# A change to a kernel

A Trainium2 kernel in Tile for eight cores. Each change is traced through the code before it is run; then its result is given, and at the end why.

## The inputs

From the reference program:

~~~python
D_MODEL = 1024
BATCH = 1
SEQ = 1024
DEPTH = 1
CHUNK = 64
EPS = 1e-6
D_FF = 2816
S5_WIDTH = D_MODEL
S5_GROUP = 16
S5_GROUPS = S5_WIDTH // S5_GROUP
S5_STATE = 64
D_INNER = 2 * D_MODEL
SSD_HEADDIM = 64
SSD_HEADS = D_INNER // SSD_HEADDIM
SSD_GROUPS = 8
SSD_HPG = SSD_HEADS // SSD_GROUPS
SSD_STATE = 128
CONV_K = 4
CONV_DIM = D_INNER + 2 * SSD_GROUPS * SSD_STATE
N_BRANCH = 2
IN_SPLITS = (S5_WIDTH, D_INNER, CONV_DIM, SSD_HEADS, N_BRANCH * D_MODEL)
D_IN = S5_WIDTH + D_INNER + CONV_DIM + SSD_HEADS + N_BRANCH * D_MODEL
kernel_name = "hybrid_s5_ssd_gated_macaron"
~~~

The reference program's inputs, by name, type and shape, before any split over the cores:

~~~text
x: bfloat16 [1, 1024, 1024]
ffn1_norm: bfloat16 [1, 1024]
ffn1_w_gate: bfloat16 [1, 1024, 2816]
ffn1_w_up: bfloat16 [1, 1024, 2816]
ffn1_w_down: bfloat16 [1, 2816, 1024]
mix_norm: bfloat16 [1, 1024]
w_in: bfloat16 [1, 1024, 9248]
conv_w: bfloat16 [1, 4, 4096]
conv_b: bfloat16 [1, 4096]
s5_A_re: bfloat16 [1, 64, 64]
s5_A_im: bfloat16 [1, 64, 64]
s5_log_dt: bfloat16 [1, 64]
s5_B_re: bfloat16 [1, 64, 64, 16]
s5_B_im: bfloat16 [1, 64, 64, 16]
s5_C_re: bfloat16 [1, 64, 16, 64]
s5_C_im: bfloat16 [1, 64, 16, 64]
s5_D: bfloat16 [1, 1024]
s5_w_glu: bfloat16 [1, 1024, 1024]
s5_b_glu: bfloat16 [1, 1024]
ssd_A_log: bfloat16 [1, 32]
ssd_dt_bias: bfloat16 [1, 32]
ssd_D: bfloat16 [1, 32]
ssd_norm: bfloat16 [1, 2048]
w_proj_s5: bfloat16 [1, 1024, 1024]
w_proj_ssd: bfloat16 [1, 2048, 1024]
b_gate: bfloat16 [1, 2048]
w_out: bfloat16 [1, 1024, 1024]
ffn2_norm: bfloat16 [1, 1024]
ffn2_w_gate: bfloat16 [1, 1024, 2816]
ffn2_w_up: bfloat16 [1, 1024, 2816]
ffn2_w_down: bfloat16 [1, 2816, 1024]
final_norm: bfloat16 [1024]
~~~

## The kernel

This version passes the check below. Parts that the changes do not touch are left out, as marked.

~~~python
import ml_dtypes
import numpy as np
import concourse.tile as tile
import concourse.bass as bass
from concourse import mybir
BF = mybir.dt.bfloat16
F32 = mybir.dt.float32
ACT = mybir.ActivationFunctionType
ALU = mybir.AluOpType
ALL = [list(range(8))]
W8 = ("core_a", "core_b", "hbm")
D = 1024
FF = 2816
EPS = 1e-6
MAGIC = 12582912.0
TWO_PI = 6.283185
def input_shard_spec():
    return {
        "ffn1_w_gate": (None, None, W8),
        "ffn1_w_up": (None, None, W8),
        "s5_A_re": (None, W8, None),
        "s5_A_im": (None, W8, None),
        "s5_log_dt": (None, W8),
        "s5_B_re": (None, W8, None, None),
        "s5_B_im": (None, W8, None, None),
        "s5_C_re": (None, W8, None, None),
        "s5_C_im": (None, W8, None, None),
        "s5_D": (None, W8),
        "ssd_D": (None, W8),
    }
def _consts():
    k = np.arange(128)
    ident = np.eye(128)
    tri = (k[:, None] <= k[None, :]).astype(np.float32)
    upper = (k[:, None] > k[None, :]).astype(np.float32)
    packed = np.concatenate([ident, tri, upper], axis=1).astype(ml_dtypes.bfloat16)
    kvec = np.repeat(np.arange(9)[None], 128, 0)
    cvec = np.repeat(np.arange(128)[None], 128, 0)
    g2 = np.stack([(k // 64 == 0), (k // 64 == 1)], 1)
    par = np.stack([((k // 16) % 2 == 0), ((k // 16) % 2 == 1)], 1)
    packf = np.concatenate([kvec, cvec, g2, par, tri], axis=1).astype(np.float32)
    return packed, packf
def kernel(tc: tile.TileContext, ins: dict, outs: list) -> None:
    nc = tc.nc
    pid = nc.partition_id()
# ... lines 46 to 48 left out
    win = ins["w_in"]
# ... lines 50 to 56 left out
    with sb_cm as sb, wp_cm as wp, wk_cm as wk, pa_cm as pa, pb_cm as pb, pt_cm as pt:
        def psA(name="psA", dtype=F32, n=512):
            return pa.tile([128, n], dtype, name=name, tag="A")
        def psS(name="psS", dtype=F32, n=512):
            return pa.tile([128, n], dtype, name=name, tag="S")
        def psT(name="psT", dtype=BF, n=1024):
            return pt.tile([128, n], dtype, name=name, tag="T")
        def psB(name="psB", n=512):
            return pb.tile([128, n], F32, name=name, tag="B")
        ea = ea_cm.__enter__()
        cb = sb.tile([128, 384], BF, name="cb")
        nc.scalar.dma_start(out=cb[:], in_=cb_d[:, :])
        n1rows = ea.tile([8, 128], BF, name="n1rows")
        nc.scalar.dma_start(out=n1rows[:], in_=ins["ffn1_norm"][0, :].rearrange("(k p) -> k p", p=128))
        def wraw(name):
            return wp.tile([128, 4096], BF, name=name, tag="w")
        junk = sb.tile([1, 1], F32, name="junk", bufs=1)
        hold = [None]
        def hold_loads(cc):
            with tc.issue_after(cc.last_trigger.ins):
                hold[0] = nc.gpsimd.memset(junk[:], 0.0).ins
        def held(dma):
            if hold[0] is not None:
                tc.add_manual_dep(dma.ins, hold[0].name, mybir.DependencyInfo(mybir.DependencyClass.Sync, mybir.DependencyReason.DATA), reason="loads behind the exchange")
        xa = []
        for b in range(8):
            if b % 4 == 0:
                xt4 = wraw("xa")
            xa.append(xt4[:, 1024 * (b % 4):1024 * (b % 4) + 1024])
            nc.sync.dma_start(out=xa[b], in_=ins["x"][0, 128 * b:128 * b + 128, :])
            if b == 1:
                G1 = wraw("G1")[:, 0:2816].rearrange("p (k c) -> p k c", k=8)
                nc.sync.dma_start(out=G1, in_=ins["ffn1_w_gate"][0].rearrange("(k p) c -> p k c", p=128))
            if b == 3:
                U1 = wraw("U1")[:, 0:2816].rearrange("p (k c) -> p k c", k=8)
                nc.sync.dma_start(out=U1, in_=ins["ffn1_w_up"][0].rearrange("(k p) c -> p k c", p=128))
        raw = ea.tile([128, 3, 4], BF, name="raw")
# ... lines 94 to 99 left out
        braw = ea.tile([128, 2, 4, 16], BF, name="braw")
        nc.sync.dma_start(out=braw[:, 0], in_=ins["s5_B_re"][0].rearrange("(q g) n m -> (g n) q m", g=2))
        nc.sync.dma_start(out=braw[:, 1], in_=ins["s5_B_im"][0].rearrange("(q g) n m -> (g n) q m", g=2))
        craw = ea.tile([128, 2, 64], BF, name="craw")
        nc.sync.dma_start(out=craw[:, 0], in_=ins["s5_C_re"][0].rearrange("g m n -> (g m) n"))
        nc.sync.dma_start(out=craw[:, 1], in_=ins["s5_C_im"][0].rearrange("g m n -> (g m) n"))
        cf = sb.tile([128, cf_np.shape[1]], F32, name="cf")
        nc.sync.dma_start(out=cf[:], in_=cf_d[:, :])
        kvec, cvec, g2m, parm, trif = cf[:, 0:9], cf[:, 9:137], cf[:, 137:139], cf[:, 139:141], cf[:, 141:269]
        ident, tri, upper = cb[:, 0:128], cb[:, 128:256], cb[:, 256:384]
        wdt = sb.tile([128, 8, 32], BF, name="wdt")
        nc.sync.dma_start(out=wdt[:], in_=win[0, :, 7168:7200].rearrange("(k p) c -> p k c", p=128))
        dtb = sb.tile([1, 32], BF, name="dtb")
        nc.sync.dma_start(out=dtb[:], in_=ins["ssd_dt_bias"][:, :])
        alog = sb.tile([128, 32], BF, name="alog")
        nc.sync.dma_start(out=alog[:], in_=ins["ssd_A_log"][0, :].partition_broadcast(128))
        dh = sb.tile([128, 4], BF, name="dh")
        nc.sync.dma_start(out=dh[:], in_=ins["ssd_D"][0, :].partition_broadcast(128))
        n1c = sb.tile([128, 8], F32, name="n1c")
# ... lines 119 to 121 left out
        v, g_ = nc.vector, nc.gpsimd
        mhalf = sb.tile([128, 1], F32, name="mhalf")
        nc.vector.memset(mhalf[:], -0.5)
        ones_f = sb.tile([128, 128], F32, name="ones_f")
        nc.vector.memset(ones_f[:], 1.0)
        ones_row = sb.tile([1, 128], BF, name="ones_row")
        nc.vector.memset(ones_row[:], 1.0)
        def rms_scale(src, n, name, sq):
            ss = sb.tile([128, 1], F32, name=name + "_ss")
            nc.scalar.activation(sq, src, ACT.Square, accum_out=ss[:])
            ms = sb.tile([128, 1], F32, name=name + "_ms")
            nc.vector.tensor_scalar(ms[:], ss[:], 1.0 / n, EPS, ALU.mult, ALU.add)
            r = sb.tile([128, 1], F32, name=name + "_r")
            nc.gpsimd.tensor_tensor(r[:], ms[:], mhalf[:], ALU.pow)
            return r
# ... lines 137 to 151 left out
        def norm_T(src, xb16, scale, name):
            jk = wk.tile([128, 512], BF, name=name + "_jk", tag="h", bufs=1)
            ss = sb.tile([128, 2], F32, name=name + "_ss")
            for h in range(2):
                hs = slice(512 * h, 512 * h + 512)
                nc.scalar.activation(jk[:], src[:, hs], ACT.Square, scale=D ** -0.5, accum_out=ss[:, h:h + 1])
            ms = sb.tile([128, 1], F32, name=name + "_ms")
            nc.vector.tensor_scalar(ms[:], ss[:, 0:1], ss[:, 1:2], EPS, ALU.add, ALU.add)
            r = sb.tile([128, 1], F32, name=name + "_r")
            nc.gpsimd.tensor_tensor(r[:], ms[:], mhalf[:], ALU.pow)
            dg = sb.tile([128, 128], BF, name=name + "_dg")
            nc.vector.tensor_scalar(dg[:], ident, r[:], None, ALU.mult)
            hT = sb.tile([128, 8, 128], BF, name=name + "_hT")
            ps = [psA(name + "_p"), psS(name + "_p")]
            for b in range(2):
                for k in range(4):
                    self_last[0] = nc.tensor.matmul(ps[b][:, 128 * k:128 * k + 128], xb16[:, 512 * b + 128 * k:512 * b + 128 * k + 128], dg[:], start=True, stop=True)
                view = ps[b][:].rearrange("p (k t) -> p k t", t=128)
                if b == 0:
                    nc.vector.tensor_tensor(hT[:, 0:4, :], view, scale[:, 0:4].unsqueeze(2).to_broadcast([128, 4, 128]), ALU.mult)
                else:
                    for k in range(4):
                        nc.scalar.activation(hT[:, 4 + k, :], view[:, k, :], ACT.Copy, scale=scale[:, 4 + k:5 + k])
            return hT
        def wtile(src, name):
            t = wp.tile([128, 4096], BF, name=name, tag="w")
            k, c = src.shape[1], src.shape[2]
            v = t[:, 0:k * c].rearrange("p (k c) -> p k c", k=k)
            held(nc.sync.dma_start(out=v, in_=src))
            return v
        def wcols(w2d, lo, n, name):
            return wtile(w2d[:, lo:lo + n].rearrange("(k p) c -> p k c", p=128), name)
        def wrows(w2d, lo, n, name):
            return wtile(w2d[lo:lo + n, :].rearrange("(k p) c -> p k c", p=128), name)
        def ffn(hT, pre, xres, xout):
            wg, wu, wd = ins[pre + "_w_gate"][0], ins[pre + "_w_up"][0], ins[pre + "_w_down"][0]
            acc = [psB(pre + "_acc") for h in range(2)]
            lo = 0
            while lo < FF:
                n = min(512, FF - lo)
                nf = n // 128
                G = wcols(wg, lo, n, pre + "_G")
                U = wcols(wu, lo, n, pre + "_U")
                Dn = wrows(wd, lo, n, pre + "_D")
                pg, pu = psA("pg"), psS("pu")
                for w, p in ((G, pg), (U, pu)):
                    for f in range(nf):
                        for k in range(8):
                            nc.tensor.matmul(p[:, f * 128:(f + 1) * 128], w[:, k, f * 128:(f + 1) * 128], hT[:, k, :], start=k == 0, stop=k == 7)
                sg = wk.tile([128, 512], BF, name="sg", tag="sg")
                nc.scalar.activation(sg[:, 0:n], pg[:, 0:n], ACT.Silu)
                a = wk.tile([128, 512], BF, name="a", tag="a", bufs=2)
                nc.vector.tensor_tensor(a[:, 0:n], pu[:, 0:n], sg[:, 0:n], ALU.mult)
                for f, h in ([(f, h) for f in range(nf) for h in range(2)] if lo + n < FF else [(f, h) for h in range(2) for f in range(nf)]):
                        nc.tensor.matmul(acc[h][:], a[:, f * 128:(f + 1) * 128], Dn[:, f, h * 512:(h + 1) * 512],
                                         start=(lo == 0 and f == 0), stop=(lo + n == FF and f == nf - 1))
                lo += n
            for h in range(2):
                hs = slice(512 * h, 512 * h + 512)
                nc.vector.scalar_tensor_tensor(xout[:, hs], acc[h][:], 0.5, xres[:, hs], ALU.mult, ALU.add)
        h1 = ea.tile([128, 8, 8, 128], BF, name="h1")
        ss1 = ea.tile([128, 8], F32, name="ss1")
        r1 = ea.tile([128, 8], F32, name="r1")
        for b in range(8):
            bs = slice(b, b + 1)
            xn = ea.tile([128, D], BF, name="xn", bufs=2)
            if b == 0:
                v.scalar_tensor_tensor(xn[:], xa[b], 1.0, xa[b], ALU.mult, ALU.mult, accum_out=ss1[:, bs])
            else:
                nc.scalar.activation(xn[:], xa[b], ACT.Square, accum_out=ss1[:, bs])
            nc.vector.tensor_scalar(ss1[:, bs], ss1[:, bs], 1.0 / D, EPS, ALU.mult, ALU.add)
            nc.gpsimd.tensor_tensor(r1[:, bs], ss1[:, bs], mhalf[:], ALU.pow)
            nc.vector.tensor_scalar(xn[:], xa[b], r1[:, bs], None, ALU.mult)
            p = psT("pxn")
            for k in range(8):
                nc.tensor.transpose(p[:, k * 128:(k + 1) * 128], xn[:, k * 128:(k + 1) * 128], ident)
            pvw = p[:].rearrange("p (k t) -> p k t", t=128)
            lastv = nc.vector.tensor_tensor(h1[:, 0:5, b, :], pvw[:, 0:5, :], n1c[:, 0:5].unsqueeze(2).to_broadcast([128, 5, 128]), ALU.mult)
            for k in range(5, 8):
                lasta = nc.scalar.activation(h1[:, k, b, :], pvw[:, k, :], ACT.Copy, scale=n1c[:, k:k + 1])
        with tc.issue_after(lastv.ins), tc.issue_after(lasta.ins):
            cdup = ea.tile([128, 2, 2, 64], BF, name="cdup")
# ... lines 234 to 236 left out
            cl = ea.tile([128, 2, 128], F32, name="cl")
# ... lines 238 to 242 left out
        xb = ea.tile([128, D], BF, name="xb")
        wd1 = ins["ffn1_w_down"][0].rearrange("(r q) c -> q r c", q=352)
        wdt_ = []
        wz = []
        def down_tile(i):
            j, rr = divmod(i, 2)
            m = 128 if j < 2 else 96
            dv = wraw("wd1")[:].rearrange("p (k c) -> p k c", k=4)
            held(nc.sync.dma_start(out=dv[0:m], in_=wd1[128 * j:128 * j + m, 4 * rr:4 * rr + 4, :]))
            wdt_.append(dv)
        def down_loads(j):
            if j == 0:
                down_tile(4)
                down_tile(5)
                held(nc.sync.dma_start(out=xb[:], in_=ins["x"][0, bass.ds(pid * 128, 128), :]))
            elif j == 1:
                for c in range(2):
                    wz.append(wcols(win[0], 1024 + 512 * c, 512, "wz"))
            else:
                for c in range(2, 4):
                    wz.append(wcols(win[0], 1024 + 512 * c, 512, "wz"))
        for i in range(4):
            down_tile(i)
        rows = ea.tile([128, 128], BF, name="rows")
# ... lines 267 to 281 left out
        for j in range(3):
            m = 128 if j < 2 else 96
            act = ea.tile([128, 8, 128], BF, name="act", bufs=2)
            nt = 2 if j == 0 else 4
            for s in range(0, 8, nt):
                n = nt * 128
                pg, pu = psA("pg"), psS("pu")
                for w, p in ((G1, pg), (U1, pu)):
                    for k in range(8):
                        nc.tensor.matmul(p[0:m, 0:n], w[:, k, 128 * j:128 * j + m], h1[:, k, s:s + nt, :].rearrange("p b t -> p (b t)"), start=k == 0, stop=k == 7)
                sg = wk.tile([128, 512], BF, name="sg", tag="sg")
                nc.scalar.activation(sg[0:m, 0:n], pg[0:m, 0:n], ACT.Silu)
                nc.vector.tensor_tensor(act[0:m, s:s + nt, :].rearrange("p b t -> p (b t)"), pu[0:m, 0:n], sg[0:m, 0:n], ALU.mult)
            rc = ea.tile([128, 8, 128], BF, name="arecv%d" % j)
            with tc.collective(replica_groups=ALL, shared_outs=[rc[0:m]], sems=1) as cc:
                inc = cc.remote_dma_broadcast_einops(rc[0:m], act[0:m], remote_sem=cc.sems[0], rearrange="R p S t -> S p R t")
                cc.wait_inc(cc.sems[0], inc, acquire=[rc[0:m]])
                hold_loads(cc)
            arecv.append(rc)
            down_loads(j)
        with tc.issue_after(lastv.ins), tc.issue_after(lasta.ins):
            prm = ea.tile([128, 3, 4], F32, name="prm")
            nc.vector.tensor_copy(prm[:], raw[:])
            lr, li = prm[:, 0, :], prm[:, 1, :]
            dts = ea.tile([128, 4], F32, name="dts")
            aneg = sb.tile([128, 32], F32, name="aneg")
            nc.scalar.activation(aneg[:], alog[:], ACT.Exp)
            nc.scalar.activation(dts[:], prm[:, 2, :], ACT.Exp)
            xx = ea.tile([128, 4], F32, name="xx")
            nc.vector.tensor_tensor(xx[:], lr, dts[:], ALU.mult)
            mag = ea.tile([128, 9, 4], F32, name="mag")
            kq = kvec.unsqueeze(2).to_broadcast([128, 9, 4])
            nc.vector.tensor_tensor(mag[:], kq, xx[:].unsqueeze(1).to_broadcast([128, 9, 4]), ALU.mult)
            nc.scalar.activation(mag[:], mag[:], ACT.Exp)
            def reduce_turns(t, tmp):
                nc.vector.tensor_scalar(tmp, t, MAGIC, None, ALU.add)
                nc.vector.tensor_scalar(tmp, tmp, MAGIC, None, ALU.subtract)
                nc.vector.tensor_tensor(t, t, tmp, ALU.subtract)
            f1 = ea.tile([128, 4], F32, name="f1")
            f1t = ea.tile([128, 4], F32, name="f1t")
# ... lines 322 to 324 left out
            ang = ea.tile([128, 19, 4], F32, name="ang")
            angt = ea.tile([128, 19, 4], F32, name="angt")
# ... lines 327 to 330 left out
            f8 = ea.tile([128, 4], F32, name="f8")
            nc.vector.tensor_copy(f8[:], ang[:, 8, :])
            rotS = sb.tile([128, 4, 128], F32, name="rotS")
            rotC = sb.tile([128, 4, 128], F32, name="rotC")
            rott = ea.tile([128, 4, 128], F32, name="rott", tag="t1")
# ... lines 336 to 339 left out
            xt2 = ea.tile([128, 4], F32, name="xt2")
            nc.scalar.activation(xt2[:], xx[:], ACT.Tanh, scale=0.5)
            sc = ea.tile([128, 19, 4], F32, name="sc")
# ... lines 343 to 345 left out
            AI = ea.tile([128, 9, 4], F32, name="AI")
            AR = ea.tile([128, 9, 4], F32, name="AR")
            NAI = ea.tile([128, 9, 4], F32, name="NAI")
# ... lines 349 to 351 left out
            rho = sb.tile([128, 4, 128], F32, name="rho")
            nc.vector.tensor_copy(rho[:], mag[:, 8, :].unsqueeze(2).to_broadcast([128, 4, 128]))
            nc.vector.memset(rho[:, :, 0:1], 0.0)
            sm = ea.tile([128, 8, 4], F32, name="sm")
            em, om, am, den, nr, ni, cr, ci = (sm[:, i, :] for i in range(8))
            tmp4 = ea.tile([128, 4], F32, name="tmp4")
# ... lines 358 to 377 left out
            bbar = ea.tile([128, 2, 4, 16], F32, name="bbar")
            bt = ea.tile([128, 4, 16], F32, name="bt")
# ... lines 380 to 386 left out
            bm = ea.tile([128, 2, 4, 2, 16], F32, name="bm")
            for g in range(2):
                v.tensor_scalar(bm[:, :, :, g, :].rearrange("p a q m -> p (a q) m"), bbar[:].rearrange("p a q m -> p (a q) m"), g2m[:, g:g + 1], None, ALU.mult)
            bmb = ea.tile([128, 2, 4, 32], BF, name="bmb")
            v.tensor_copy(bmb[:], bm[:].rearrange("p a q g m -> p a q (g m)"))
            big = [128, 9, 4, 32]
            bk = lambda a: a.unsqueeze(3).to_broadcast(big)
            cq = lambda i: cl[:, i].rearrange("p (q m) -> p q m", m=32).unsqueeze(1).to_broadcast(big)
            CA = sb.tile([128, 2, 9, 4, 32], BF, name="CA")
            t1 = ea.tile(big, F32, name="t1")
            t2 = ea.tile(big, F32, name="t2", bufs=2)
# ... lines 398 to 400 left out
            t3 = ea.tile(big, F32, name="t3", tag="t1")
            t4 = ea.tile(big, F32, name="t4", tag="t2", bufs=2)
# ... lines 403 to 405 left out
            X = ea.tile([128, 2, 8, 4, 32], BF, name="X")
# ... lines 407 to 409 left out
            for i, (s0, s1) in enumerate(((AR, NAI), (AI, AR))):
                t5 = ea.tile(big, F32, name="t5", tag="t1")
                t6 = ea.tile(big, F32, name="t6", tag="t2", bufs=2)
# ... lines 413 to 415 left out
            vec = sb.tile([128, 128], F32, name="vec")
# ... lines 417 to 420 left out
            bgluh = sb.tile([128, 8], F32, name="bgluh")
            nc.vector.tensor_scalar(bgluh[:], bglu, 0.5, None, ALU.mult)
            Ddiag = sb.tile([128, 128], BF, name="Ddiag")
            v.tensor_scalar(Ddiag[:], ident, vec[:, 48:49], None, ALU.mult)
            cwd = sb.tile([128, 4, 4, 128], BF, name="cwd")
# ... lines 426 to 429 left out
            DI = sb.tile([128, 4, 128], BF, name="DI")
            dhf = sb.tile([128, 4], F32, name="dhf")
# ... lines 432 to 434 left out
        x1 = sb.tile([128, D], F32, name="x1")
# ... lines 436 to 441 left out
        xbf = sb.tile([128, D], BF, name="xbf")
        for h in range(2):
            hs = slice(512 * h, 512 * h + 512)
            v.scalar_tensor_tensor(x1[:, hs], acc1[h][:], 0.5, xb[:, hs], ALU.mult, ALU.add)
            v.tensor_copy(xbf[:, hs], x1[:, hs])
        def wdyn(t, off, base, n):
            view = t[:, off:off + 8 * n].rearrange("p (k c) -> p k c", k=8)
            held(nc.sync.dma_start(out=view, in_=win[0, :, bass.ds(base + pid * n, n)].rearrange("(k p) c -> p k c", p=128)))
            return view
# ... lines 451 to 453 left out
        hT = norm_T(x1, xbf, nmc, "nm")
        with tc.issue_after(self_last[0].ins):
            Bp = sb.tile([128, 2, 8, 128], BF, name="Bp")
# ... lines 457 to 461 left out
            Kbd = sb.tile([128, 8, 128], BF, name="Kbd")
# ... lines 463 to 471 left out
        mi_cm = tc.sbuf_pool(name="mi", bufs=1, reuse_waits="tile")
        mi = mi_cm.__enter__()
        hall = mi.tile([128, 8, 8, 128], BF, name="hall")
# ... lines 475 to 478 left out
        dtf = sb.tile([128, 32], F32, name="dtf")
        nc.scalar.activation(dtf[:], pd[:], ACT.Softplus)
        dts_send = sb.tile([128, 8, 8], F32, name="dts_send")
        v.tensor_copy(dts_send[:, :, 0:4], dtf[:].rearrange("p (s h) -> p s h", h=4))
        v.scalar_tensor_tensor(dts_send[:, :, 4:8], dtf[:].rearrange("p (s h) -> p s h", h=4), -1.0, aneg[:].rearrange("p (s h) -> p s h", h=4), ALU.mult, ALU.mult)
        dtr = sb.tile([128, 8, 8], F32, name="dtr")
        with tc.collective(replica_groups=ALL, shared_outs=[hall[:], dtr[:]], sems=2) as cc:
            n0 = cc.remote_dma_broadcast_einops(hall[:], hT[:], remote_sem=cc.sems[0], repeat="R p k t -> S p R k t")
            n1 = cc.remote_dma_broadcast_einops(dtr[:], dts_send[:], remote_sem=cc.sems[1], rearrange="R p S f -> S p R f")
            cc.wait_inc(cc.sems[0], n0, acquire=[hall[:]])
            cc.wait_inc(cc.sems[1], n1, acquire=[dtr[:]])
            hold_loads(cc)
        bg = sb.tile([1, 2048], BF, name="bg", tag="yall")
        nc.scalar.dma_start(out=bg[:], in_=ins["b_gate"][:, :])
        zs = sb.tile([128, 2048], BF, name="zs")
        gt = sb.tile([128, 2048], BF, name="gt")
# ... lines 495 to 500 left out
        for c in range(4):
            w = wcols(win[0], 7200 + 512 * c, 512, "wgt")
            p = psA("pgt")[:]
            for k in range(8):
                nc.tensor.matmul(p, hT[:, k, :], w[:, k, :], start=k == 0, stop=False)
            nc.tensor.matmul(p, ones_row[:], bg[:, 512 * c:512 * c + 512], start=False, stop=True)
            th = wk.tile([128, 512], BF, name="th", tag="sg")
            nc.scalar.activation(th[:], p, ACT.Tanh, scale=0.5)
            v.tensor_scalar(gt[:, 512 * c:512 * c + 512], th[:], 0.5, 0.5, ALU.mult, ALU.add)
        def proj(w, lo, s):
            p = psA("pp")
            for k in range(8):
                nc.tensor.matmul(p[:].rearrange("p (r t) -> p r t", t=128), w[:, k, lo:lo + 128], hall[:, 4 * s:4 * s + 4, k, :], start=k == 0, stop=k == 7)
            return p
        uT = mi.tile([128, 1024], BF, name="uT")
# ... lines 516 to 520 left out
        s5t = lambda name, tag: mi.tile([128, 2, 4, 128], F32, name=name, tag=tag)
# ... lines 522 to 538 left out
        S = mi.tile([128, 2, 4, 129], BF, name="S")
# ... lines 540 to 550 left out
        pre = mi.tile([128, 4, 3 + 1024], BF, name="pre")
        v.memset(pre[:, :, 0:3], 0.0)
        post = mi.tile([128, 4, 1024], BF, name="post")
        def xbc(s):
            for b, (w, lo) in enumerate(((wx_, 0), (wx_, 128), (wB_, 0), (wC_, 0))):
                p = proj(w, lo, s)
                v.tensor_copy(pre[:, b, 3 + 512 * s:515 + 512 * s], p[:])
                p = psB("pcv")
                for t in range(4):
                    nc.tensor.matmul(p[:], cwd[:, b, t, :], pre[:, b, 512 * s + t:512 * s + t + 512], start=t == 0, stop=t == 3)
                nc.scalar.activation(post[:, b, 512 * s:512 * s + 512], p[:], ACT.Silu, bias=vec[:, 65 + b:66 + b])
        xbc(0)
        dA = mi.tile([128, 32], F32, name="dA")
        v.tensor_copy(dA[:].rearrange("p (r h) -> p r h", h=4), dtr[:, :, 4:8])
        dhi = mi.tile([128, 32], BF, name="dhi")
# ... lines 566 to 569 left out
        acum = mi.tile([128, 64], F32, name="acum")
        v.tensor_copy(acum[:], pq[:])
        ex = mi.tile([128, 3, 32], F32, name="ex")
# ... lines 573 to 575 left out
        dtw = mi.tile([128, 8, 4], F32, name="dtw")
        v.tensor_tensor(dtw[:], dtr[:, :, 0:4], ex[:, 0, :].rearrange("p (r h) -> p r h", h=4), ALU.mult)
        Eall = mi.tile([128, 8, 4, 128], BF, name="Eall")
        for c in range(8):
            rh = wk.tile([128, 4, 128], BF, name="rh", tag="a", bufs=2)
# ... lines 581 to 584 left out
        ysend = mi.tile([128, 8, 256], BF, name="ysend")
        hst = mi.tile([128, 256], F32, name="hst")
# ... lines 587 to 589 left out
        def ssd(c):
            cs = slice(128 * c, 128 * c + 128)
            px = psT("pxt")
            for b in range(3):
                nc.tensor.transpose(px[:, 128 * b:128 * b + 128], post[:, b, cs], ident)
            xt = wk.tile([128, 256], BF, name="xt")
            nc.scalar.copy(xt[:], px[:, 0:256])
            Bt = wk.tile([128, 128], BF, name="Bt")
            nc.scalar.copy(Bt[:], px[:, 256:384])
            xdt = wk.tile([128, 256], BF, name="xdt")
            h4 = lambda a: a.rearrange("p (h d) -> p h d", h=4)
            bc = lambda a: a.unsqueeze(2).to_broadcast([128, 4, 64])
            v.tensor_tensor(h4(xdt[:]), h4(px[:, 0:256]), bc(dtr[:, c, 0:4]), ALU.mult)
            xw = wk.tile([128, 256], BF, name="xw")
            g_.tensor_tensor(h4(xw[:]), h4(xt[:]), bc(dtw[:, c, :]), ALU.mult)
            pcb = psT("pcb", F32, 128)
            nc.tensor.matmul(pcb[:], post[:, 2, cs], post[:, 3, cs], start=True, stop=True)
            cbm = wk.tile([128, 128], BF, name="cbm")
            v.tensor_tensor(cbm[:], pcb[:], tri, ALU.mult)
            wT = wk.tile([128, 4, 128], BF, name="wT", tag="wT", bufs=2)
            v.tensor_tensor(wT[:], Eall[:, c], cbm[:].unsqueeze(1).to_broadcast([128, 4, 128]), ALU.mult)
            pyd = psS("pyd")
            for h in range(4):
                hs = slice(64 * h, 64 * h + 64)
                nc.tensor.matmul(pyd[:, hs], wT[:, h, :], xdt[:, hs], start=True, stop=False)
                nc.tensor.matmul(pyd[:, hs], DI[:, h, :], xt[:, hs], start=False, stop=True)
            if c == 0:
                nc.scalar.copy(ysend[:, c, :], pyd[:, 0:256])
            else:
                nc.tensor.matmul(pyd[:, 256:512], post[:, 3, cs], prevs[c - 1][:], start=True, stop=True)
                yd = wk.tile([128, 256], F32, name="yd")
                nc.scalar.copy(yd[:], pyd[:, 0:256])
                yo = wk.tile([128, 256], F32, name="yo")
                v.tensor_tensor(h4(yo[:]), h4(pyd[:, 256:512]), bc(ex[:, 1, 4 * c:4 * c + 4]), ALU.mult)
                g_.tensor_tensor(ysend[:, c, :], yo[:], yd[:], ALU.add)
            if c < 7:
                pst = psS("pst", n=256)
                nc.tensor.matmul(pst[:], Bt[:], xw[:], start=True, stop=True)
                if c == 0:
                    v.tensor_copy(hst[:], pst[:])
                else:
                    v.tensor_tensor(h4(hst[:]), h4(hst[:]), bc(ex[:, 2, 4 * c:4 * c + 4]), ALU.mult)
                    v.tensor_tensor(hst[:], hst[:], pst[:], ALU.add)
                prev = prevs[c] = wk.tile([128, 256], BF, name="prev")
                nc.scalar.copy(prev[:], hst[:])
# ... lines 635 to 637 left out
        gsend = mi.tile([128, 8, 128], BF, name="gsend")
        ut = uT[:].rearrange("p (c t) -> p t c", t=8)
        gs = gsend[:].rearrange("p r (c t) -> p t (r c)", t=8)
        for hf in range(2):
            py = psB("py")[:]
            o3 = py.rearrange("p (t c) -> p t c", t=4)
            nc.tensor.matmul(o3, Ddiag[:], ut[:, 4 * hf:4 * hf + 4, :], start=True, stop=False, skip_group_check=True)
            for d in range(4 * hf + 4):
                t0 = max(d, 4 * hf)
                nc.tensor.matmul(o3[:, t0 - 4 * hf:4, :], Kbd[:, d, :], ut[:, t0 - d:4 * hf + 4 - d, :], start=False, stop=False, skip_group_check=True)
            for t in range(4):
                for i in range(2):
                    for q in range(4):
                        nc.tensor.matmul(o3[32 * q:32 * q + 32, t, :], CA[:, i, 4 * hf + t + 1, q, :], S[:, i, q, 0:128],
                                         start=False, stop=(t == 3 and i == 1), skip_group_check=True)
            nc.scalar.activation(gs[:, 4 * hf:4 * hf + 4, :], o3, ACT.Gelu_apprx_tanh)
        gT = sb.tile([128, 8, 128], BF, name="gT")
        with tc.collective(replica_groups=ALL, shared_outs=[gT[:]], sems=1) as cc:
            n0 = cc.remote_dma_broadcast_einops(gT[:], gsend[:], remote_sem=cc.sems[0], rearrange="R p S t -> S p R t")
            cc.wait_inc(cc.sems[0], n0, acquire=[gT[:]])
        for c in range(4, 8):
            ssd(c)
        yall = sb.tile([128, 8, 256], BF, name="yall", tag="yall")
        with tc.collective(replica_groups=ALL, shared_outs=[yall[:]], sems=1) as cc:
            n0 = cc.remote_dma_broadcast_einops(yall[:], ysend[:], remote_sem=cc.sems[0], rearrange="R p S t -> S p R t")
            cc.wait_inc(cc.sems[0], n0, acquire=[yall[:]])
        mi_cm.__exit__(None, None, None)
        la_cm = tc.sbuf_pool(name="la", bufs=1, reuse_waits="tile")
        la = la_cm.__enter__()
        gl = la.tile([128, 8, 128], BF, name="gl")
        for c in range(2):
# ... lines 669 to 673 left out
            th = wk.tile([128, 4, 128], BF, name="thg", tag="sg")
# ... lines 675 to 678 left out
        m_s5 = la.tile([128, D], F32, name="m_s5")
# ... lines 680 to 685 left out
        yz = la.tile([128, 2048], BF, name="yz")
        v.tensor_tensor(yz[:], yall[:].rearrange("p a b -> p (a b)"), zs[:], ALU.mult)
        yjk = la.tile([128, 2048], BF, name="yjk")
        rs = rms_scale(yz[:], 2048, "ns", yjk[:])
        yT = la.tile([128, 16, 128], BF, name="yT")
# ... lines 691 to 698 left out
        m2_ = la.tile([128, D], F32, name="m2_")
        mrg = la.tile([128, D], BF, name="mrg")
        mT = la.tile([128, 8, 128], BF, name="mT")
# ... lines 702 to 713 left out
        x2 = x1
        x2b = la.tile([128, D], BF, name="x2b")
# ... lines 716 to 719 left out
        h2T = norm_T(x2, x2b, n2c, "n2")
        x3 = x1
        ffn(h2T, "ffn2", x2[:], x3)
        fin = la.tile([128, D], BF, name="fin")
        nc.scalar.dma_start(out=fin[:], in_=ins["final_norm"][:].partition_broadcast(128))
        ob = la.tile([128, D], BF, name="ob")
        ssf = sb.tile([128, 2], F32, name="ssf")
        xf = la.tile([128, D], F32, name="xf")
        for h in range(2):
            hs = slice(512 * h, 512 * h + 512)
            nc.scalar.activation(ob[:, hs], x3[:, hs], ACT.Square, scale=D ** -0.5, accum_out=ssf[:, h:h + 1])
            v.tensor_tensor(xf[:, hs], x3[:, hs], fin[:, hs], ALU.mult)
        msf = sb.tile([128, 1], F32, name="msf")
        v.tensor_scalar(msf[:], ssf[:, 0:1], ssf[:, 1:2], EPS, ALU.add, ALU.add)
        rf = sb.tile([128, 1], F32, name="rf")
        g_.tensor_tensor(rf[:], msf[:], mhalf[:], ALU.pow)
        v.tensor_scalar(ob[:, 0:640], xf[:, 0:640], rf[:], None, ALU.mult)
        nc.scalar.activation(ob[:, 640:1024], xf[:, 640:1024], ACT.Copy, scale=rf[:])
        oall = la.tile([128, 8, D], BF, name="oall")
        with tc.collective(replica_groups=ALL, shared_outs=[oall[:]], sems=1) as cc:
            n0 = cc.remote_dma_broadcast_einops(oall[:], ob[:], remote_sem=cc.sems[0], repeat="R p t -> S p R t")
            cc.wait_inc(cc.sems[0], n0, acquire=[oall[:]])
        nc.sync.dma_start(out=outs[0][0].rearrange("(r p) d -> p r d", p=128), in_=oall[:])
        la_cm.__exit__(None, None, None)
~~~

## The check

Each version is built for the chip and then run in the instruction-level simulator with its race detector on. The run must end, and the outputs must be finite and agree with the reference within bounds. A version can fail by a data race, a semaphore race, a deadlock, NaN or inf, wrong values, a read of memory that it has not written, or a refusal by the build. The simulator fills memory that was never written with NaN and refuses most reads of bytes that still belong to an earlier tile. Tile gives a tile its slot at its first write; tiles of one tag take their slots in the order in which the code first writes them, while other ready work may be reordered; a deadlock over slots is found when the kernel is built.

## Change 1, to the kernel above

~~~diff
--- before.py
+++ after.py
@@ -3,6 +3,7 @@
 import concourse.tile as tile
 import concourse.bass as bass
 from concourse import mybir
+from concourse.replica_groups import get_dma_mask_from_physical, logical_to_physical_core_id
 BF = mybir.dt.bfloat16
 F32 = mybir.dt.float32
 ACT = mybir.ActivationFunctionType
@@ -16,6 +17,7 @@
 TWO_PI = 6.283185
 def input_shard_spec():
     return {
+        "x": (None, W8, None),
         "ffn1_w_gate": (None, None, W8),
         "ffn1_w_up": (None, None, W8),
         "s5_A_re": (None, W8, None),
@@ -78,18 +80,12 @@
         def held(dma):
             if hold[0] is not None:
                 tc.add_manual_dep(dma.ins, hold[0].name, mybir.DependencyInfo(mybir.DependencyClass.Sync, mybir.DependencyReason.DATA), reason="loads behind the exchange")
-        xa = []
-        for b in range(8):
-            if b % 4 == 0:
-                xt4 = wraw("xa")
-            xa.append(xt4[:, 1024 * (b % 4):1024 * (b % 4) + 1024])
-            nc.sync.dma_start(out=xa[b], in_=ins["x"][0, 128 * b:128 * b + 128, :])
-            if b == 1:
-                G1 = wraw("G1")[:, 0:2816].rearrange("p (k c) -> p k c", k=8)
-                nc.sync.dma_start(out=G1, in_=ins["ffn1_w_gate"][0].rearrange("(k p) c -> p k c", p=128))
-            if b == 3:
-                U1 = wraw("U1")[:, 0:2816].rearrange("p (k c) -> p k c", k=8)
-                nc.sync.dma_start(out=U1, in_=ins["ffn1_w_up"][0].rearrange("(k p) c -> p k c", p=128))
+        xb = ea.tile([128, D], BF, name="xb")
+        nc.sync.dma_start(out=xb[:], in_=ins["x"][0])
+        G1 = wraw("G1")[:, 0:2816].rearrange("p (k c) -> p k c", k=8)
+        nc.sync.dma_start(out=G1, in_=ins["ffn1_w_gate"][0].rearrange("(k p) c -> p k c", p=128))
+        U1 = wraw("U1")[:, 0:2816].rearrange("p (k c) -> p k c", k=8)
+        nc.sync.dma_start(out=U1, in_=ins["ffn1_w_up"][0].rearrange("(k p) c -> p k c", p=128))
         raw = ea.tile([128, 3, 4], BF, name="raw")
         with nc.allow_non_contiguous_dma(reason="small parameters"):
             nc.sync.dma_start(out=raw[:, 0, :], in_=ins["s5_A_re"][0].rearrange("(q g) n -> (g n) q", g=2))
@@ -149,7 +145,8 @@
                     else:
                         nc.vector.tensor_tensor(o, view, scale[:, b + e:b + e + w].unsqueeze(2).to_broadcast([128, w, 128]), ALU.mult)
         self_last = [None]
-        def norm_T(src, xb16, scale, name):
+        evac = [None, None]
+        def norm_T(src, xb16, scale, name, pool):
             jk = wk.tile([128, 512], BF, name=name + "_jk", tag="h", bufs=1)
             ss = sb.tile([128, 2], F32, name=name + "_ss")
             for h in range(2):
@@ -161,17 +158,17 @@
             nc.gpsimd.tensor_tensor(r[:], ms[:], mhalf[:], ALU.pow)
             dg = sb.tile([128, 128], BF, name=name + "_dg")
             nc.vector.tensor_scalar(dg[:], ident, r[:], None, ALU.mult)
-            hT = sb.tile([128, 8, 128], BF, name=name + "_hT")
+            hT = pool.tile([128, 8, 128], BF, name=name + "_hT")
             ps = [psA(name + "_p"), psS(name + "_p")]
             for b in range(2):
                 for k in range(4):
                     self_last[0] = nc.tensor.matmul(ps[b][:, 128 * k:128 * k + 128], xb16[:, 512 * b + 128 * k:512 * b + 128 * k + 128], dg[:], start=True, stop=True)
                 view = ps[b][:].rearrange("p (k t) -> p k t", t=128)
                 if b == 0:
-                    nc.vector.tensor_tensor(hT[:, 0:4, :], view, scale[:, 0:4].unsqueeze(2).to_broadcast([128, 4, 128]), ALU.mult)
+                    evac[0] = nc.vector.tensor_tensor(hT[:, 0:4, :], view, scale[:, 0:4].unsqueeze(2).to_broadcast([128, 4, 128]), ALU.mult)
                 else:
                     for k in range(4):
-                        nc.scalar.activation(hT[:, 4 + k, :], view[:, k, :], ACT.Copy, scale=scale[:, 4 + k:5 + k])
+                        evac[1] = nc.scalar.activation(hT[:, 4 + k, :], view[:, k, :], ACT.Copy, scale=scale[:, 4 + k:5 + k])
             return hT
         def wtile(src, name):
             t = wp.tile([128, 4096], BF, name=name, tag="w")
@@ -209,26 +206,14 @@
             for h in range(2):
                 hs = slice(512 * h, 512 * h + 512)
                 nc.vector.scalar_tensor_tensor(xout[:, hs], acc[h][:], 0.5, xres[:, hs], ALU.mult, ALU.add)
-        h1 = ea.tile([128, 8, 8, 128], BF, name="h1")
-        ss1 = ea.tile([128, 8], F32, name="ss1")
-        r1 = ea.tile([128, 8], F32, name="r1")
-        for b in range(8):
-            bs = slice(b, b + 1)
-            xn = ea.tile([128, D], BF, name="xn", bufs=2)
-            if b == 0:
-                v.scalar_tensor_tensor(xn[:], xa[b], 1.0, xa[b], ALU.mult, ALU.mult, accum_out=ss1[:, bs])
-            else:
-                nc.scalar.activation(xn[:], xa[b], ACT.Square, accum_out=ss1[:, bs])
-            nc.vector.tensor_scalar(ss1[:, bs], ss1[:, bs], 1.0 / D, EPS, ALU.mult, ALU.add)
-            nc.gpsimd.tensor_tensor(r1[:, bs], ss1[:, bs], mhalf[:], ALU.pow)
-            nc.vector.tensor_scalar(xn[:], xa[b], r1[:, bs], None, ALU.mult)
-            p = psT("pxn")
-            for k in range(8):
-                nc.tensor.transpose(p[:, k * 128:(k + 1) * 128], xn[:, k * 128:(k + 1) * 128], ident)
-            pvw = p[:].rearrange("p (k t) -> p k t", t=128)
-            lastv = nc.vector.tensor_tensor(h1[:, 0:5, b, :], pvw[:, 0:5, :], n1c[:, 0:5].unsqueeze(2).to_broadcast([128, 5, 128]), ALU.mult)
-            for k in range(5, 8):
-                lasta = nc.scalar.activation(h1[:, k, b, :], pvw[:, k, :], ACT.Copy, scale=n1c[:, k:k + 1])
+        h1T = norm_T(xb, xb, n1c, "n1", ea)
+        lastv, lasta = evac
+        h1 = [ea.tile([128, 8, 4, 128], BF, name="h1_%d" % g) for g in range(2)]
+        with tc.collective(replica_groups=ALL, shared_outs=[h1[0][:], h1[1][:]], sems=2) as cc:
+            incs = [cc.remote_dma_broadcast_einops(h1[g][:], h1T[:, 4 * g:4 * g + 4, :], remote_sem=cc.sems[g], repeat="R p k t -> S p R k t") for g in range(2)]
+            for g in range(2):
+                cc.wait_inc(cc.sems[g], incs[g], acquire=[h1[g][:]])
+            hold_loads(cc)
         with tc.issue_after(lastv.ins), tc.issue_after(lasta.ins):
             cdup = ea.tile([128, 2, 2, 64], BF, name="cdup")
             for g in range(2):
@@ -240,7 +225,7 @@
             v.tensor_copy(cl[:, 0], pc[:, 0:128])
             v.tensor_scalar(cl[:, 1], pc[:, 128:256], -1.0, None, ALU.mult)
         arecv = []
-        xb = ea.tile([128, D], BF, name="xb")
+        after = []
         wd1 = ins["ffn1_w_down"][0].rearrange("(r q) c -> q r c", q=352)
         wdt_ = []
         wz = []
@@ -254,7 +239,6 @@
             if j == 0:
                 down_tile(4)
                 down_tile(5)
-                held(nc.sync.dma_start(out=xb[:], in_=ins["x"][0, bass.ds(pid * 128, 128), :]))
             elif j == 1:
                 for c in range(2):
                     wz.append(wcols(win[0], 1024 + 512 * c, 512, "wz"))
@@ -282,16 +266,18 @@
         for j in range(3):
             m = 128 if j < 2 else 96
             act = ea.tile([128, 8, 128], BF, name="act", bufs=2)
-            nt = 2 if j == 0 else 4
-            for s in range(0, 8, nt):
-                n = nt * 128
-                pg, pu = psA("pg"), psS("pu")
-                for w, p in ((G1, pg), (U1, pu)):
-                    for k in range(8):
-                        nc.tensor.matmul(p[0:m, 0:n], w[:, k, 128 * j:128 * j + m], h1[:, k, s:s + nt, :].rearrange("p b t -> p (b t)"), start=k == 0, stop=k == 7)
+            ps = [(psA("pg"), psS("pu")) for q in range(2)]
+            for g in ((0,), (1,)) if j == 0 else ((0, 1),):
+                for q in range(2):
+                    for w, p in ((G1, ps[q][0]), (U1, ps[q][1])):
+                        for k in [4 * gg + kk for gg in g for kk in range(4)]:
+                            nc.tensor.matmul(p[0:m, :].rearrange("p (r t) -> p r t", t=128), w[:, k, 128 * j:128 * j + m], h1[k // 4][:, 4 * q:4 * q + 4, k % 4, :], start=k == 0, stop=k == 7)
+            for q in range(2):
+                pg, pu = ps[q]
                 sg = wk.tile([128, 512], BF, name="sg", tag="sg")
-                nc.scalar.activation(sg[0:m, 0:n], pg[0:m, 0:n], ACT.Silu)
-                nc.vector.tensor_tensor(act[0:m, s:s + nt, :].rearrange("p b t -> p (b t)"), pu[0:m, 0:n], sg[0:m, 0:n], ALU.mult)
+                aj = nc.scalar.activation(sg[0:m, :], pg[0:m, :], ACT.Silu)
+                vj = nc.vector.tensor_tensor(act[0:m, 4 * q:4 * q + 4, :].rearrange("p b t -> p (b t)"), pu[0:m, :], sg[0:m, :], ALU.mult)
+            after.append((vj, aj))
             rc = ea.tile([128, 8, 128], BF, name="arecv%d" % j)
             with tc.collective(replica_groups=ALL, shared_outs=[rc[0:m]], sems=1) as cc:
                 inc = cc.remote_dma_broadcast_einops(rc[0:m], act[0:m], remote_sem=cc.sems[0], rearrange="R p S t -> S p R t")
@@ -299,7 +285,7 @@
                 hold_loads(cc)
             arecv.append(rc)
             down_loads(j)
-        with tc.issue_after(lastv.ins), tc.issue_after(lasta.ins):
+        with tc.issue_after(after[0][0].ins), tc.issue_after(after[0][1].ins):
             prm = ea.tile([128, 3, 4], F32, name="prm")
             nc.vector.tensor_copy(prm[:], raw[:])
             lr, li = prm[:, 0, :], prm[:, 1, :]
@@ -389,6 +375,7 @@
                 v.tensor_scalar(bm[:, :, :, g, :].rearrange("p a q m -> p (a q) m"), bbar[:].rearrange("p a q m -> p (a q) m"), g2m[:, g:g + 1], None, ALU.mult)
             bmb = ea.tile([128, 2, 4, 32], BF, name="bmb")
             v.tensor_copy(bmb[:], bm[:].rearrange("p a q g m -> p a q (g m)"))
+        with tc.issue_after(after[1][0].ins), tc.issue_after(after[1][1].ins):
             big = [128, 9, 4, 32]
             bk = lambda a: a.unsqueeze(3).to_broadcast(big)
             cq = lambda i: cl[:, i].rearrange("p (q m) -> p q m", m=32).unsqueeze(1).to_broadcast(big)
@@ -439,7 +426,7 @@
             m = 128 if j < 2 else 96
             nc.tensor.matmul(acc1[h][:], arecv[j][0:m, r, :], wdt_[2 * j + r // 4][0:m, r % 4, 512 * h:512 * h + 512],
                              start=(j == 0 and r == 0), stop=(j == 2 and r == 7))
-        xbf = sb.tile([128, D], BF, name="xbf")
+        xbf = ea.tile([128, D], BF, name="xbf")
         for h in range(2):
             hs = slice(512 * h, 512 * h + 512)
             v.scalar_tensor_tensor(x1[:, hs], acc1[h][:], 0.5, xb[:, hs], ALU.mult, ALU.add)
@@ -451,7 +438,7 @@
         wt0, wt1 = wraw("wux"), wraw("wBC")
         wu_, wx_ = wdyn(wt0, 0, 0, 128), wdyn(wt0, 1024, 3072, 256)
         wB_, wC_ = wdyn(wt1, 0, 5120, 128), wdyn(wt1, 1024, 6144, 128)
-        hT = norm_T(x1, xbf, nmc, "nm")
+        hT = norm_T(x1, xbf, nmc, "nm", sb)
         with tc.issue_after(self_last[0].ins):
             Bp = sb.tile([128, 2, 8, 128], BF, name="Bp")
             for i in range(2):
@@ -498,15 +485,6 @@
             for k in range(8):
                 nc.tensor.matmul(p[:], hT[:, k, :], w[:, k, :], start=k == 0, stop=k == 7)
             nc.scalar.activation(zs[:, 512 * c:512 * c + 512], p[:], ACT.Silu)
-        for c in range(4):
-            w = wcols(win[0], 7200 + 512 * c, 512, "wgt")
-            p = psA("pgt")[:]
-            for k in range(8):
-                nc.tensor.matmul(p, hT[:, k, :], w[:, k, :], start=k == 0, stop=False)
-            nc.tensor.matmul(p, ones_row[:], bg[:, 512 * c:512 * c + 512], start=False, stop=True)
-            th = wk.tile([128, 512], BF, name="th", tag="sg")
-            nc.scalar.activation(th[:], p, ACT.Tanh, scale=0.5)
-            v.tensor_scalar(gt[:, 512 * c:512 * c + 512], th[:], 0.5, 0.5, ALU.mult, ALU.add)
         def proj(w, lo, s):
             p = psA("pp")
             for k in range(8):
@@ -548,6 +526,15 @@
         q3 = lambda a: a.rearrange("p (q c) -> p q c", q=4)
         v.tensor_tensor(S[:, 0, :, 1:129], q3(n1_), q3(n2_), ALU.subtract)
         v.tensor_tensor(S[:, 1, :, 1:129], q3(n3_), q3(n4_), ALU.add)
+        for c in range(4):
+            w = wcols(win[0], 7200 + 512 * c, 512, "wgt")
+            p = psA("pgt")[:]
+            for k in range(8):
+                nc.tensor.matmul(p, hT[:, k, :], w[:, k, :], start=k == 0, stop=False)
+            nc.tensor.matmul(p, ones_row[:], bg[:, 512 * c:512 * c + 512], start=False, stop=True)
+            th = wk.tile([128, 512], BF, name="th", tag="sg")
+            nc.scalar.activation(th[:], p, ACT.Tanh, scale=0.5)
+            v.tensor_scalar(gt[:, 512 * c:512 * c + 512], th[:], 0.5, 0.5, ALU.mult, ALU.add)
         pre = mi.tile([128, 4, 3 + 1024], BF, name="pre")
         v.memset(pre[:, :, 0:3], 0.0)
         post = mi.tile([128, 4, 1024], BF, name="post")
@@ -582,6 +569,26 @@
             pse = psT("pse", F32, 512)
             nc.tensor.matmul(pse[:], upper, rh[:].rearrange("p h t -> p (h t)"), start=True, stop=True)
             nc.scalar.activation(Eall[:, c].rearrange("p h t -> p (h t)"), pse[:], ACT.Exp)
+        gsend = mi.tile([128, 8, 128], BF, name="gsend")
+        ut = uT[:].rearrange("p (c t) -> p t c", t=8)
+        gs = gsend[:].rearrange("p r (c t) -> p t (r c)", t=8)
+        for hf in range(2):
+            py = psB("py")[:]
+            o3 = py.rearrange("p (t c) -> p t c", t=4)
+            nc.tensor.matmul(o3, Ddiag[:], ut[:, 4 * hf:4 * hf + 4, :], start=True, stop=False, skip_group_check=True)
+            for d in range(4 * hf + 4):
+                t0 = max(d, 4 * hf)
+                nc.tensor.matmul(o3[:, t0 - 4 * hf:4, :], Kbd[:, d, :], ut[:, t0 - d:4 * hf + 4 - d, :], start=False, stop=False, skip_group_check=True)
+            for t in range(4):
+                for i in range(2):
+                    for q in range(4):
+                        nc.tensor.matmul(o3[32 * q:32 * q + 32, t, :], CA[:, i, 4 * hf + t + 1, q, :], S[:, i, q, 0:128],
+                                         start=False, stop=(t == 3 and i == 1), skip_group_check=True)
+            nc.scalar.activation(gs[:, 4 * hf:4 * hf + 4, :], o3, ACT.Gelu_apprx_tanh)
+        gT = sb.tile([128, 8, 128], BF, name="gT")
+        with tc.collective(replica_groups=ALL, shared_outs=[gT[:]], sems=1) as cc:
+            n0 = cc.remote_dma_broadcast_einops(gT[:], gsend[:], remote_sem=cc.sems[0], rearrange="R p S t -> S p R t")
+            cc.wait_inc(cc.sems[0], n0, acquire=[gT[:]])
         ysend = mi.tile([128, 8, 256], BF, name="ysend")
         hst = mi.tile([128, 256], F32, name="hst")
         prevs = {}
@@ -635,26 +642,6 @@
         for c in range(4):
             ssd(c)
         xbc(1)
-        gsend = mi.tile([128, 8, 128], BF, name="gsend")
-        ut = uT[:].rearrange("p (c t) -> p t c", t=8)
-        gs = gsend[:].rearrange("p r (c t) -> p t (r c)", t=8)
-        for hf in range(2):
-            py = psB("py")[:]
-            o3 = py.rearrange("p (t c) -> p t c", t=4)
-            nc.tensor.matmul(o3, Ddiag[:], ut[:, 4 * hf:4 * hf + 4, :], start=True, stop=False, skip_group_check=True)
-            for d in range(4 * hf + 4):
-                t0 = max(d, 4 * hf)
-                nc.tensor.matmul(o3[:, t0 - 4 * hf:4, :], Kbd[:, d, :], ut[:, t0 - d:4 * hf + 4 - d, :], start=False, stop=False, skip_group_check=True)
-            for t in range(4):
-                for i in range(2):
-                    for q in range(4):
-                        nc.tensor.matmul(o3[32 * q:32 * q + 32, t, :], CA[:, i, 4 * hf + t + 1, q, :], S[:, i, q, 0:128],
-                                         start=False, stop=(t == 3 and i == 1), skip_group_check=True)
-            nc.scalar.activation(gs[:, 4 * hf:4 * hf + 4, :], o3, ACT.Gelu_apprx_tanh)
-        gT = sb.tile([128, 8, 128], BF, name="gT")
-        with tc.collective(replica_groups=ALL, shared_outs=[gT[:]], sems=1) as cc:
-            n0 = cc.remote_dma_broadcast_einops(gT[:], gsend[:], remote_sem=cc.sems[0], rearrange="R p S t -> S p R t")
-            cc.wait_inc(cc.sems[0], n0, acquire=[gT[:]])
         for c in range(4, 8):
             ssd(c)
         yall = sb.tile([128, 8, 256], BF, name="yall", tag="yall")
@@ -717,27 +704,36 @@
             cs = slice(512 * c, 512 * c + 512)
             v.tensor_tensor(x2[:, cs], po[c][:], x1[:, cs], ALU.add)
             v.tensor_copy(x2b[:, cs], x2[:, cs])
-        h2T = norm_T(x2, x2b, n2c, "n2")
+        h2T = norm_T(x2, x2b, n2c, "n2", la)
         x3 = x1
         ffn(h2T, "ffn2", x2[:], x3)
         fin = la.tile([128, D], BF, name="fin")
         nc.scalar.dma_start(out=fin[:], in_=ins["final_norm"][:].partition_broadcast(128))
-        ob = la.tile([128, D], BF, name="ob")
+        oall = la.tile([128, 8, D], BF, name="oall")
+        ob = oall[:, 0, :]
+        osq = la.tile([128, 512], BF, name="osq")
         ssf = sb.tile([128, 2], F32, name="ssf")
         xf = la.tile([128, D], F32, name="xf")
+        msf = sb.tile([128, 1], F32, name="msf")
+        rf = sb.tile([128, 1], F32, name="rf")
         for h in range(2):
-            hs = slice(512 * h, 512 * h + 512)
-            nc.scalar.activation(ob[:, hs], x3[:, hs], ACT.Square, scale=D ** -0.5, accum_out=ssf[:, h:h + 1])
-            v.tensor_tensor(xf[:, hs], x3[:, hs], fin[:, hs], ALU.mult)
-        msf = sb.tile([128, 1], F32, name="msf")
+            nc.scalar.activation(osq[:], x3[:, 512 * h:512 * h + 512], ACT.Square, scale=D ** -0.5, accum_out=ssf[:, h:h + 1])
+        v.tensor_tensor(xf[:, 0:512], x3[:, 0:512], fin[:, 0:512], ALU.mult)
         v.tensor_scalar(msf[:], ssf[:, 0:1], ssf[:, 1:2], EPS, ALU.add, ALU.add)
-        rf = sb.tile([128, 1], F32, name="rf")
         g_.tensor_tensor(rf[:], msf[:], mhalf[:], ALU.pow)
+        v.tensor_tensor(xf[:, 512:1024], x3[:, 512:1024], fin[:, 512:1024], ALU.mult)
         v.tensor_scalar(ob[:, 0:640], xf[:, 0:640], rf[:], None, ALU.mult)
         nc.scalar.activation(ob[:, 640:1024], xf[:, 640:1024], ACT.Copy, scale=rf[:])
-        oall = la.tile([128, 8, D], BF, name="oall")
         with tc.collective(replica_groups=ALL, shared_outs=[oall[:]], sems=1) as cc:
-            n0 = cc.remote_dma_broadcast_einops(oall[:], ob[:], remote_sem=cc.sems[0], repeat="R p t -> S p R t")
-            cc.wait_inc(cc.sems[0], n0, acquire=[oall[:]])
+            for arm in tc.SwitchCoreId([mybir.EngineType.Pool], n=128):
+                rank = arm.logical % 8
+                base = arm.logical - rank
+                phys = [logical_to_physical_core_id(base + r, arm.node_id_4) for r in range(8)]
+                masks = [get_dma_mask_from_physical(p, phys[0]) for p in phys]
+                if rank == 0:
+                    cc.wait_entry_barrier(synchronizes=[oall[:]])
+                    cc.wait_inc(cc.sems[0], sum(bin(m).count("1") for m in masks[1:]), acquire=[oall[:]])
+                else:
+                    cc.remote_dma(oall[:, rank, :], ob, remote_sem=cc.sems[0], pid=phys[0] % 8, routing_id=arm.pa.rid, dma_engine_mask=masks[rank])
         nc.sync.dma_start(out=outs[0][0].rearrange("(r p) d -> p r d", p=128), in_=oall[:])
         la_cm.__exit__(None, None, None)
~~~

### Trace

1. Hunks in order.
 - An import of two core-id helpers.
 - `input_shard_spec` adds `"x": (None, W8, None)`.
 - The `xa` loads go. `xb` (ea, [128,1024] BF) loads from `ins["x"][0]`. G1 and U1 are now the first two tiles of tag "w".
 - `norm_T` gains `pool` and records `evac`.
 - The eight-block norm goes. `norm_T(xb, xb, n1c, "n1", ea)` gives `h1T`, and an exchange with two semaphores fills `h1[0]` and `h1[1]`.
 - The later `xb` load is removed.
 - The j loop holds two pairs of A/S banks at once.
 - The parameter block is tied to `after[0]`, and from `big` on to `after[1]`.
 - `xbf` moves to ea. The wgt loop moves behind S. The gsend/gT block moves ahead of ssd.
 - `h2T` moves to la. The tail uses `ob = oall[:, 0, :]`, and rank 0 alone collects.

2. Shard of x. The spec splits axis 1 of [1,1024,1024] by 8, so `ins["x"][0]` is [128,1024] and matches `xb`. Is shard r the same as rank r? The old line took `bass.ds(pid * 128, 128)`. The gate columns are sharded with W8, while `"(r q) c -> q r c"` pairs shard r with receive index R in `arecv[j][0:m, r, :]`. Passing values therefore require shard index = R. The act exchange sends block S to core S, whose residual was block pid, so pid = S. The new shard is the same block.

3. `norm_T` for n1. Its inputs are `mhalf`, `ident` (cb) and `n1c`, all already read by the old norm at this point. The matmul gives `xb16.T @ diag(r)` in fp32, in one A bank and one S bank. Eight matmuls each write 128 columns with start=True. Each later start clears the bits of its bank but not the data, and nothing accumulates, so earlier columns stay. The PSUM page states exactly this. Scale indices run 0:4 and 4..7, the whole of n1c. The DVE evacuation takes one PSUM input, which is legal. `lastv, lasta = evac` unpacks values at once, so later calls do not alter them.

4. First exchange. Source `h1T[:, 4g:4g+4, :]` is [128,4,128] and destination [128,8,4,128] under `"R p k t -> S p R k t"`, the form that `hall` already uses. Each g has its own semaphore, waited with its own `incs[g]`, so one half's arrivals cannot meet the other half's wait. Both halves are acquired before use.

 `hold_loads(cc)` now sets `hold[0]` before `down_tile(0..3)`. Those sync loads wait for a Pool memset issued behind the last trigger. That trigger needs h1T, which needs xb and parameter loads issued earlier on sync or scalar without hold. No cycle follows.

5. j loop, j=0. Trips: g=0: q=0 writes pg0 and pu0 with k=0..3, and q=1 writes pg1 and pu1. g=1 adds k=4..7 to each. Start occurs only at k=0, stop at k=7. Could an interleaved start clear another group's bits? Each tile is its own 2 KiB bank ([128,512] F32), and two live tiles never share one, so no.
 Operand: `h1[k // 4][:, 4q:4q+4, k % 4, :]` is [128,4,128] and the output view is [m,4,128], so 512 columns. At j=2, m=96 and G1 columns 256:352 end exactly at 352.
 Token order is rank-major, t = 128r + t', and act keeps [rank, t], as before.

6. Does the loop deadlock over slots? It needs two A and two S banks live. The pool counts are in the left-out lines 50 to 56. Eight banks split over A, S, B and T permit two each: acc1 and the ffn `acc` take two B together. At j=1 the first new psA waits for the Silu of j=0 on pg0, an earlier instruction that waits for no j=1 work. With two buffers the loop moves. The count itself is not printed.

7. Tag "w". The order was xa, G1, xa, U1, wd0..3, wd4, wd5, wz×4, wux, wBC, wgt×4. It is now the same without the two xa. Fewer tiles precede each request, and releases (G1 and U1 after j=2, wd after acc1, wz after the zs loop) do not depend on later loads. wgt is still written after wBC and its readers now come after the u projection. That projection needs wux and hall only, neither behind wgt.

8. Issue edges. Parameter work on DVE and ACT now follows `vj` and `aj` of j=0, and from `big` on those of j=1. Do any j-loop operations need parameter results? They read G1, U1, h1 and the loop's own pg, pu and sg. The exchanges wait on act. The first reader of CA, Kbd and the like is after x1. No backward edge is visible.

9. Moved blocks. wgt reads hT, bg and ones_row, all written earlier; bg shares tag "yall", and its last read still precedes yall's first write. `gt` is read only in the later left-out merge. gsend reads uT, S, Kbd, CA and Ddiag, whose writers precede it. py uses tag B between the pcv tiles of xbc(0) and xbc(1), and each py is evacuated by the Gelu before its slot returns. gT's collective keeps its order ahead of yall on all ranks; Pool work of ssd (xw) after it waits for peers whose gsend does not depend on ssd.

10. Pools. `xbf` in ea is written and read in norm_T "nm" before `mi` opens, alongside X and bmb, which are also in ea. The hT for nm stays in sb, needed since wgt reads it under mi. `h2T` in la is used by ffn inside la. Space in ea: `xn` 2×2 KiB leaves, h1T and xbf add 4 KiB, h1 stays at 16 KiB. la loses ob (2 KiB), gains osq (1 KiB) and h2T (2 KiB), while sb loses 4 KiB. Growth is small.

11. Tail arithmetic. `osq` takes the squares, so ob is written only by the final scale: DVE 0:640 and ACT 640:1024, disjoint. xf halves are both written before the scales. rf precedes both uses.

12. Final gather. Rank r≠0 sends its `oall[:, 0, :]` to `oall[:, r, :]` on rank 0. Slices 1..7 are distinct, and slice 0 on rank 0 is its own ob. Rank 0 waits for the sum of popcounts of `masks[1:]`. A partial count could not meet it, since the total needs every engine of seven senders; this fits the rule that only the full count shows that data landed, if each masked engine posts one increment. `wait_entry_barrier(synchronizes=[oall[:]])` is called on rank 0 only; how `remote_dma` waits for peers' readiness is library behaviour not printed.

13. Output DMA. `in_=oall[:]` runs on every core. On core 5, who writes slices 1..7? Nobody. That copy of the output is not the reference there. Previously all cores held the full result. Is it a failure? On core 0 every slice is written and acquired first. `oall` is also declared in `shared_outs` and gets its slot on every core by the ob write. Whether the check reads cores 1..7, or their read is refused, is not shown by a printed line. The lines build a result meant for rank 0 alone, so this stays the main open risk, first as G, then as E or F.

14. Weighing. Indices, accumulation groups, semaphores and slot order all trace clean. The riskiest new access is the read of `oall` by the output DMA; on rank 0 it is closed by `cc.wait_inc(cc.sems[0], sum(...), acquire=[oall[:]])`, on the other ranks only if their copies are not judged. The forecast is a pass with limited confidence.

Verdict before the run: it passes the check (chance of passing: 62 in 100).

### Result

The version read memory that it had not written, or went out of bounds.

~~~text
concourse.bass_interp.WorkerFailure: Worker process crashed during simulation: 2 (exit code 1), 3 (exit code 1), 4 (exit code 1), 5 (exit code 1), 6 (exit code 1), 7 (exit code 1), 8 (exit code 1)
Worker 2 raised RuntimeError: Attempt to read data for sbuf tensor oall_2216 (id: 282) accessed memory that's potentially conflicting with
- t5_494 (line 398, id: 90)
- pre_900 (line 538, id: 131)
- post_902 (line 540, id: 132)
- dA_967 (line 550, 
~~~

## Why change 1 failed

Another version passed the same check. Against the failing version:

~~~diff
--- before.py
+++ after.py
@@ -704,13 +704,15 @@
             cs = slice(512 * c, 512 * c + 512)
             v.tensor_tensor(x2[:, cs], po[c][:], x1[:, cs], ALU.add)
             v.tensor_copy(x2b[:, cs], x2[:, cs])
+        oall = la.tile([128, 8, D], BF, name="oall")
+        ob = oall[:, 0, :]
+        for r in range(1, 8):
+            g_.memset(oall[:, r, :], 0.0)
         h2T = norm_T(x2, x2b, n2c, "n2", la)
         x3 = x1
         ffn(h2T, "ffn2", x2[:], x3)
         fin = la.tile([128, D], BF, name="fin")
         nc.scalar.dma_start(out=fin[:], in_=ins["final_norm"][:].partition_broadcast(128))
-        oall = la.tile([128, 8, D], BF, name="oall")
-        ob = oall[:, 0, :]
         osq = la.tile([128, 512], BF, name="osq")
         ssf = sb.tile([128, 2], F32, name="ssf")
         xf = la.tile([128, D], F32, name="xf")
@@ -724,16 +726,21 @@
         v.tensor_tensor(xf[:, 512:1024], x3[:, 512:1024], fin[:, 512:1024], ALU.mult)
         v.tensor_scalar(ob[:, 0:640], xf[:, 0:640], rf[:], None, ALU.mult)
         nc.scalar.activation(ob[:, 640:1024], xf[:, 640:1024], ACT.Copy, scale=rf[:])
-        with tc.collective(replica_groups=ALL, shared_outs=[oall[:]], sems=1) as cc:
+        parts = [oall[:, :, 256 * i:256 * i + 256] for i in range(4)]
+        with tc.collective(replica_groups=ALL, shared_outs=parts, sems=4) as cc:
             for arm in tc.SwitchCoreId([mybir.EngineType.Pool], n=128):
                 rank = arm.logical % 8
                 base = arm.logical - rank
                 phys = [logical_to_physical_core_id(base + r, arm.node_id_4) for r in range(8)]
                 masks = [get_dma_mask_from_physical(p, phys[0]) for p in phys]
                 if rank == 0:
-                    cc.wait_entry_barrier(synchronizes=[oall[:]])
-                    cc.wait_inc(cc.sems[0], sum(bin(m).count("1") for m in masks[1:]), acquire=[oall[:]])
+                    cc.wait_entry_barrier(synchronizes=parts)
+                    for i in range(4):
+                        cc.wait_inc(cc.sems[i], sum(bin(m).count("1") for m in masks[1:]), acquire=[parts[i]])
                 else:
-                    cc.remote_dma(oall[:, rank, :], ob, remote_sem=cc.sems[0], pid=phys[0] % 8, routing_id=arm.pa.rid, dma_engine_mask=masks[rank])
-        nc.sync.dma_start(out=outs[0][0].rearrange("(r p) d -> p r d", p=128), in_=oall[:])
+                    for i in range(4):
+                        cc.remote_dma(parts[i][:, rank, :], parts[i][:, 0, :], remote_sem=cc.sems[i], pid=phys[0] % 8, routing_id=arm.pa.rid, dma_engine_mask=masks[rank])
+        o3 = outs[0][0].rearrange("(r p) d -> p r d", p=128)
+        for i in range(4):
+            nc.sync.dma_start(out=o3[:, :, 256 * i:256 * i + 256], in_=parts[i])
         la_cm.__exit__(None, None, None)
~~~

On ranks 1 to 7 slices 1 to 7 of `oall` are never written. Their only writer, `cc.remote_dma(oall[:, rank, :], ob, ..., pid=phys[0] % 8, ...)`, targets rank 0, and locally each core writes only `ob = oall[:, 0, :]`. Yet `nc.sync.dma_start(out=outs[0][0]..., in_=oall[:])` stands outside the arms and runs on every core. The bytes still belong to earlier tiles, such as `pre`, `post` and `dA`, so the read is refused. The crash list, 2 to 8 with 1 absent, fits seven non-root ranks if workers count from 1. The rule, that most reads of bytes still owned by an earlier tile are refused, comes from the check's text and, for this read, the message.

In the repair, `g_.memset(oall[:, r, :], 0.0)` for r in 1 to 7 gives every core a local writer of those slices. Moving `oall` ahead of `norm_T` only places that earlier. Splitting into `parts` changes granularity, not this fault. The memset makes the read defined, but ranks 1 to 7 now output zeros in blocks 1 to 7 and their own block in place of block 0; the full result still exists only on rank 0.

On a chip the DMA would copy stale SBUF bytes into those ranks' outputs. If only rank 0's output counts, that does no damage; the printed lines do not say which outputs count.

The trace in hindsight. Step 13 found the place, asked on core 5 "who writes slices 1..7? Nobody", and then left it open: whether "their read is refused, is not shown by a printed line". The check's own text points to it: the simulator "refuses most reads of bytes that still belong to an earlier tile". Its remark that `oall` "gets its slot on every core by the ob write" is true but does not close the question: a slot is not a write of slices 1 to 7. Step 14 then narrowed the question to whether those copies "are not judged", although the refusal happens at the read, before any comparison.

Step 12 is loose where rank 0 "waits": `cc.wait_inc` only declares the count, and rank 0's later read of `oall` waits. Other ranks announce no arrivals; the join pads their count, which orders nothing into their slices.

Step 9 has the Pool work of ssd wait for the peers' `gsend`. `cc.wait_inc` itself holds no engine here; later accesses of `gT` wait for those arrivals.

Step 7 has the old tag order wrong in detail: it lists xa, G1, xa, U1, but the code shows xa, G1, U1, xa, since U1 is requested at block 3 and the second xa at block 4.

To carry over. When an all-to-all broadcast becomes a gather to one rank, follow every read of the gathered tile that all ranks still execute, and check on a non-root rank that each slice it covers has a writer there.
